# A change to a kernel

A Trainium2 kernel in raw Bass. Each change is traced through the code before it is run; then its result is given, and at the end why.

## The inputs

From the reference program:

~~~python
D_MODEL = 1024
BATCH = 1
SEQ = 256
DEPTH = 2
N_MIXERS = 2
SB_HEADS = 16
SB_HEAD_DIM = D_MODEL // SB_HEADS
SB_BLOCK = 128
RET_HEADS = 4
RET_QK_DIM = D_MODEL // RET_HEADS
RET_V_DIM = 2 * D_MODEL // RET_HEADS
RET_CHUNK = 128
ROPE_BASE = 10000.0
MLP_HIDDEN = 4 * D_MODEL
RMS_EPS = 1e-6
GN_EPS = 1e-6
N_SB_LAYERS = (DEPTH + N_MIXERS - 1) // N_MIXERS
N_RET_LAYERS = DEPTH // N_MIXERS
F32 = jnp.float32
N_A_LAYERS = DEPTH // 2
N_B_LAYERS = DEPTH - N_A_LAYERS
EPS = 1e-6
NEG_INF = -1e30
ROPE_THETA = 10000.0
GLA_HEADS = 4
GLA_DK = D_MODEL // (2 * GLA_HEADS)
GLA_DV = D_MODEL // GLA_HEADS
GLA_GATE_RANK = 16
GLA_TAU = 16.0
GLA_CHUNK = 64
GLA_IN = 2 * GLA_HEADS * GLA_DK + 2 * GLA_HEADS * GLA_DV + GLA_GATE_RANK
NSA_HEADS = 16
NSA_KV_HEADS = 4
NSA_GROUP = NSA_HEADS // NSA_KV_HEADS
NSA_HEAD_DIM = D_MODEL // NSA_HEADS
CMP_BLOCK = 32
CMP_STRIDE = 16
CMP_HIDDEN = 4 * NSA_HEAD_DIM
SEL_BLOCK = 64
SEL_TOPK = 16
WINDOW = 512
NSA_QCHUNK = 32
FFN_DIM = 2816
def setup_inputs(seed=0):
    out = dict(first_inputs(seed))
    for name, value in second_inputs(seed + 1).items():
        if name != "x":
            out[name + "_2"] = value
    return out
def setup_inputs(seed=0):
    import zlib
    import numpy as np
    out = dict(_drawn_inputs(seed))
    spreads = {}
    factors = {'norm_ffn_2': 3.129,
     'gla_norm_2': 4.837,
     'kv_norm_2': 8.0,
     'cmp_pe_k_2': 64.0,
     'cmp_pe_v_2': 64.0,
     'ffn_conv_b_2': 3.095,
     'norm_final_2': 8.678}
    for name, (base, spread) in spreads.items():
        noise = np.random.default_rng([zlib.crc32(name.encode()), seed]).standard_normal(out[name].shape)
        drawn = base * np.exp(spread * noise) if base else spread * noise
        out[name] = __import__('jax').numpy.asarray(drawn.astype(out[name].dtype))
    for name, factor in factors.items():
        out[name] = (out[name] * factor).astype(out[name].dtype)
    return out
~~~

## The kernel

This version passes the check below. Parts that the changes do not touch are left out, as marked.

~~~python
import numpy as np
import concourse.bass as bass
from concourse import mybir
F32 = mybir.dt.float32
F32R = mybir.dt.float32r
I32 = mybir.dt.int32
ALU = mybir.AluOpType
ACT = mybir.ActivationFunctionType
AX = mybir.AxisListType
T = 256
D = 1024
P = 128
TT = T // P
KT = D // P
# ... lines 15 to 25 left out
S_GAIN = 0
S_CONV = S_GAIN + GAINS * KT
# ... lines 28 to 33 left out
S_TOTAL = S_ID + P
N_LOW = KT * 16
N_GATE = KT * 48
# ... lines 37 to 49 left out
G_GLA = 112
# ... lines 51 to 54 left out
def build(nc, ws, small, narrow, tables, decay, rows, x_in, out):
    from contextlib import ExitStack
    ctx = ExitStack()
    with ctx:
# ... lines 59 to 65 left out
        x_hi, x_lo = sb("x_hi", [P, KT, T], F32R), sb("x_lo", [P, KT, T], F32R)
        y_hi, y_lo = sb("y_hi", [P, 12, T], F32R), sb("y_lo", [P, 12, T], F32R)
        n_hi, n_lo = sb("n_hi", [P, N_TOTAL], F32R), sb("n_lo", [P, N_TOTAL], F32R)
        sm = sb("sm", [P, S_TOTAL])
# ... lines 70 to 74 left out
        ps = ctx.enter_context(nc.psum_tensor("ps", [P, 8, 512], F32))
        ident = sm[:, S_ID:S_ID + P]
# ... lines 77 to 94 left out
        sb_q, sb_k, sb_v = region(0, KT, T), region(2048, KT, T), region(4096, TT, D)
        sb_e = region(8192, 3 * 2, 384).rearrange("p (s i) n -> p s i n", i=2)
        sb_s, sb_a = region(10496, 2, 2, 384), region(12032, 2, 2, 384)
        rt_q, rt_k = region(0, KT, T), region(2048, KT, T)
# ... lines 99 to 126 left out
        ns_q, ns_qr = region(11392, KT, T), region(13440, KT, T)
# ... lines 128 to 144 left out
        xT_hi, xT_lo = sem("xT_hi"), sem("xT_lo")
# ... lines 146 to 183 left out
        XT_OF = {0: 0, 1: 1, 2: 2, 3: 3, 5: 4, 6: 5, 7: 6, "7b": 7, 8: 8}
        WARM = {1: 2, 2: 2, 3: 2, 5: 7, 6: 2, 7: 2, 8: 2}
        GAIN_OF = {0: 0, 1: 1, 2: 2, 3: 3, 5: 4, 6: 5, 7: 6, "7b": 7, 8: 8}
# ... lines 187 to 239 left out
        def _(pool):
# ... lines 241 to 265 left out
            for u in range(8):
                dst = rt_q if u < 4 else rt_k
                v = dst[:, 2 * (u % 4):2 * (u % 4) + 2, :]
                a, b = rt_c[:, u % 2, :], rt_n[:, u % 2, :]
                pool.wait_ge(rt_u.freed, u + 1)
                gp.tensor_tensor(v[:, 0, :], a[:, 0:T], b[:, T:2 * T], ALU.subtract)
                gp.tensor_tensor(v[:, 1, :], b[:, 0:T], a[:, T:2 * T], ALU.add).then_inc(rt_qk, 1)
            for hd in range(RET_HEADS):
                pool.wait_ge(rt_ms, hd + 1)
                gp.tensor_tensor(rs8[:, 2 * hd:2 * hd + 2], ms8[:, 2 * hd:2 * hd + 2], power[:, 0:2], ALU.pow)\
                  .then_inc(rt_rs, 1)
            norm_power(3)
            norm_power(4)
            norm_power(5)
            pool.wait_ge(gl_mx, 1)
            for t in range(TT):
                r = gp.memset(gl_a[t][:, :, :], 0.0)
            r.then_inc(gl_az, 1)
            for j in range(8):
                n = 2 << j
                pool.wait_ge(gl_ex, j + 1)
                w, k = gl_level(gl_w[j], j)[:, :, 0:n // 2], gl_level(gl_k, j)[:, :, 0:n // 2]
                gp.tensor_tensor(w, w, k, ALU.mult).then_inc(gl_wk, 1)
            pool.wait_ge(row_in, 32)
            for t in range(TT):
                pool.wait_ge(gl_sl, t + 1)
                gp.tensor_tensor(gl_r[:, t, :], gl_r[:, t, :], rowg[:, :], ALU.mult).then_inc(gl_rg, 1)
            for t in range(TT):
                pool.wait_ge(gl_m, t + 1)
                gp.tensor_tensor(rs8[:, 4 * t:4 * t + 4], ms8[:, 4 * t:4 * t + 4], power[:, 0:4], ALU.pow)\
                  .then_inc(gl_p, 1)
            norm_power(6)
            def ffn(n):
                freed, ready, base, tap, sl, pr, hh = ffn_s[n]
                st = ffn_h[n]
                def up(c, turn):
                    for u in (2 * c, 2 * c + 1):
                        pool.wait_ge(sl, plus(u + 1, turn, 6))
                        gp.tensor_tensor(prod[:, u % 2, :], silu[:, u % 2, :], conv[:, u % 2, 1, :], ALU.mult)\
                          .then_inc(pr, 1)
                        pool.wait_ge(hh, plus(u + 1, turn, 6))
                        i = 4 * (c % 3) + u % 2
                        gp.tensor_tensor(y_lo[:, i, :], prod[:, u % 2, :], y_hi[:, i, :].bitcast(F32), ALU.subtract)\
                          .then_inc(ready, 1)
                st.run(pool, up, lambda c, turn: None)
# ... lines 311 to 317 stand in the diff
            pool.wait_ge(ns_xr, 2)
            rcos = tab[:, C_RCOS:C_RCOS + T].unsqueeze(1).broadcast_to([P, 2, T])
            for i in range(6):
                pool.wait_ge(ns_u.freed, 4 if i < 2 else 6 + i)
                dst, raw = (ns_t1[:, i, :, :], ns_k[:, i, :, :]) if i < 2 else \
                    (ns_qr[:, 2 * (i - 2):2 * (i - 2) + 2, :], ns_q[:, 2 * (i - 2):2 * (i - 2) + 2, :])
                gp.tensor_tensor(dst, raw, rcos, ALU.mult).then_inc(ns_cos, 1)
            for it in range(16):
                pool.wait_ge(ns_co, it + 1)
                for t in range(2):
                    v = ns_s[:, it % 3, :, P * t:P * t + P * (t + 1)]
                    f = ns_f[:, it % 2, :, t:t + 1].broadcast_to([P, 2, P * (t + 1)])
                    r = gp.tensor_tensor(v, v, f, ALU.mult)
                r.then_inc(ns_pr, 1)
            norm_power(8)
            ffn(1)
            norm_power(9)
        @block.tensor
        def _(pe):
            mm = nc.tensor.matmul
            def keep_clock(count):
                for _ in range(count):
                    mm(ps[:, 7, :], ident, sm[:, 0:512], start=True, stop=True, skip_group_check=True)
            def norm(n):
                if n in WARM:
                    keep_clock(WARM[n])
                for t in range(TT):
                    if n in XS_OF:
                        pe.wait_ge(xs_ready, 2 * XS_OF[n] + t + 1)
                    for k in range(KT):
                        r = nc.tensor.transpose(ps[:, 4 + k // 2, (k % 2) * T + t * P:(k % 2) * T + (t + 1) * P],
                                                xs[:, t, k * P:(k + 1) * P], ident)
# ... lines 350 to 357 stand in the diff
                mm(o, lh, rh, start=start, stop=False, skip_group_check=True)
                mm(o, lh, rl, start=False, stop=False, skip_group_check=True)
                return mm(o, ll, rh, start=False, stop=stop, skip_group_check=True)
            def transposed(g, u, freed, first=None, turn=None, each=0, units=0):
                split(g, turn, each)
                if u >= 3:
                    pe.wait_ge(freed, plus(u - 2, turn, units))
                s = g % RING
                for j in range(2):
                    for k in range(KT):
                        if first is not None and j == 0:
                            x_tiles(first, k)
                        c = k * 256 + j * P
                        r = mm3(ps[:, bank(u), j * T:(j + 1) * T], w_hi[:, s, c:c + P], w_lo[:, s, c:c + P],
                                x_hi[:, k, :], x_lo[:, k, :], k == 0, k == KT - 1)
                r.then_inc(done, 1)
            def natural(g, u, freed):
                for e in range(2):
                    split(g + e)
                    s = (g + e) % RING
                    for t in range(TT):
                        if e == 0 and u + t >= 3:
                            pe.wait_ge(freed, u + t - 2)
                        for k in range(4):
                            x = 4 * e + k
                            r = mm3(ps[:, bank(u + t), :], x_hi[:, x, t * P:(t + 1) * P], x_lo[:, x, t * P:(t + 1) * P],
                                    w_hi[:, s, k * 512:(k + 1) * 512], w_lo[:, s, k * 512:(k + 1) * 512],
                                    x == 0, x == KT - 1)
                    r.then_inc(done, 1)
            def accumulate(g, tiles, first, last, turn=None, each=0):
                split(g, turn, each)
                s = g % RING
                order = [(k, j) for k in range(2) for j in range(4)]
                for k, j in sorted(order, key=lambda kj: kj[1]) if last else order:
                    t, c = j // 2, k * D + (j % 2) * 512
                    r = mm3(ps[:, j, :], y_hi[:, tiles[k], t * P:(t + 1) * P], y_lo[:, tiles[k], t * P:(t + 1) * P],
                            w_hi[:, s, c:c + 512], w_lo[:, s, c:c + 512], first and k == 0, last and k == 1)
                    if last and (k, j) == (1, 1):
                        r.then_inc(half_done, 1)
                r.then_inc(done, 1)
            def hidden(n, st, freed, ready):
                def up(c, turn):
                    for i in range(2):
# ... lines 401 to 508 left out
            for k in range(KT):
                x_tiles(5, k)
                r = mm3(ps[:, 4, 0:T], n_hi[:, 16 * k:16 * k + P], n_lo[:, 16 * k:16 * k + P],
                        x_hi[:, k, :], x_lo[:, k, :], k == 0, k == KT - 1)
            r.then_inc(gl_pj, 1)
            for u in range(1, 5):
                transposed(G_GLA + u - 1, u, gl_u.freed)
            for i in range(2):
                pe.wait_ge(gl_u.freed, 5 + i - 2)
                for j in range(2):
                    c = S_ALPHA + (2 * i + j) * P
                    r = mm(ps[:, bank(5 + i), j * T:(j + 1) * T], sm[0:16, c:c + P], gl_low, start=True, stop=True)
                r.then_inc(gl_pj, 1)
            for c in range(4):
                natural(G_GLA + 4 + 2 * c, 7 + 2 * c, gl_u.freed)
# ... lines 524 to 552 left out
            for t in range(TT):
                pe.wait_ge(gl_yr, t + 1)
                for k in range(KT):
# ... lines 556 to 560 left out
            for i in range(4):
                accumulate(G_GLA + 12 + i, (2 * i, 2 * i + 1), i == 0, i == 3)
# ... lines 563 to 570 left out
            for k in range(KT):
                x_tiles("7b", k)
                c = N_LOW + 48 * k
                r = mm3(ps[:, bank(6), 0:T], n_hi[:, c:c + P], n_lo[:, c:c + P], x_hi[:, k, :], x_lo[:, k, :],
                        k == 0, k == KT - 1)
# ... lines 576 to 614 left out
            def ns_cmp_kv():
                pe.wait_ge(ns_hr, 3)
                for c in range(2):
                    r = mm(ps[:, 2, 384:448], sm[:, S_W2K + c * P:S_W2K + (c + 1) * P], ns_h[:, 2, c, :],
                           start=c == 0, stop=c == 1)
                r.then_inc(ns_kv, 1)
                for g in range(2):
                    for c in range(2):
                        r = mm(ps[:, 3, 384 + g * 64:384 + (g + 1) * 64], ns_hv[:, g, c, :],
                               sm[:, S_W2V + c * 64:S_W2V + (c + 1) * 64], start=c == 0, stop=c == 1)
# ... lines 625 to 690 left out
                ns_t_(it)
                if it == 0:
                    ns_hidden_t()
                if it == 3:
                    ns_cmp_kv()
                if it == 11:
                    ns_cmp_v()
            ns_pv_(15).then_inc(ns_o, 1)
            pe.wait_ge(ns_od, 4)
            for i in range(4):
                accumulate(G_NSA + 14 + i, (2 * i, 2 * i + 1), i == 0, i == 3)
            norm(8)
            hidden(8, ffn_h[1], ffn_s[1][0], ffn_s[1][1])
        @block.scalar
        def _(act):
            A = nc.scalar.activation
            steps = [0]
            act.dma_start(sm[:, :], small).then_inc(loaded, 16)
            act.dma_start(narrow_raw, narrow).then_inc(loaded, 16)
            act.dma_start(tab[:, :], tables[0]).then_inc(tab_in, 16)
            act.dma_start(rowg[:, :], rows[0:1, :].partition_broadcast(P)).then_inc(row_in, 16)
            def link(ins):
                steps[0] += 1
                ins.then_inc(act_step, 1)
                act.wait_ge(act_step, steps[0])
            def sumsq(n):
                for t in range(TT):
                    if n == 0:
                        act.wait_ge(x_loaded[t], 16)
                    else:
                        act.wait_ge(h_ready, H_AT[n] - (2 if n != 5 else 1) * (1 - t))
                    A(xs[:, t, :], h[:, t, :], ACT.Square, accum_out=ssq[:, t:t + 1]).then_inc(ss_ready, 1)
            def hi(g, turn=None, each=0):
                s = g % RING
                act.wait_ge(weights_in[s], 16 * (g // RING + 1) + (0 if turn is None else turn * (16 * each // RING)))
                A(w_hi[:, s, :], ring[:, s, :], ACT.Copy).then_inc(hi_ready, 1)
            def refill(g, turn=None, each=0):
                if g + RING < G_END:
                    act.wait_ge(done, plus(g + 1, turn, each))
                    hi(g + RING, turn, each)
            def norm_tiles(n):
                i = XT_OF[n]
                for b in range(4):
# ... lines 734 to 741 stand in the diff
                norm_tiles(n)
            def evac(u, g, dst, freed, func=ACT.Copy, scale=1.0, after=None):
                if after is not None:
                    act.wait_ge(freed, after)
                act.wait_ge(done, g + 1)
                A(dst, ps[:, bank(u), :], func, scale=scale).then_inc(freed, 1)
            def mlp(n):
                freed, ready, hh, sq = mlp_s[n]
                st = mlp_h[n]
                def up(c, turn):
                    for u in (2 * c, 2 * c + 1):
                        g = st.up(c) + u % 2
                        act.wait_ge(done, plus(g + 1, turn, st.each))
                        if u >= 2:
                            act.wait_ge(ready, plus(u - 1, turn, 6))
                        A(relu[:, u % 2, :], ps[:, bank(u), :], ACT.Relu).then_inc(freed, 1)
                        act.wait_ge(freed, plus(u + 1, turn, 6))
                        i = 4 * (c % 3) + 2 * (u % 2)
                        A(y_hi[:, i:i + 2, :], relu[:, u % 2, :].rearrange("p (a t) -> p a t", t=T), ACT.Square)\
                            .then_inc(hh, 1)
                        refill(g, turn, st.each)
                def down(c, turn):
                    for i in range(st.dn - (c == st.chunks - 1)):
                        refill(st.down(c) + i, turn, st.each)
                st.run(act, up, down)
            def ffn(n):
                freed, ready, base, tap, sl, pr, hh = ffn_s[n]
                st = ffn_h[n]
                col = S_CONV + n * FFN_TILES * 8
                def par(u, j, turn):
                    c = col + 8 * u + j
                    return sm[:, c:c + 1] if turn is None else sm[:, bass.ds(turn * 48 + c, 1)]
                def up(c, turn):
                    for u in (2 * c, 2 * c + 1):
                        g = st.up(c) + u % 2
                        act.wait_ge(done, plus(g + 1, turn, st.each))
                        if u >= 2:
                            act.wait_ge(ready, plus(u - 1, turn, 6))
                        for e in range(2):
                            r = A(conv[:, u % 2, e, :], ps[:, bank(u), e * T:(e + 1) * T], ACT.Identity,
                                  scale=par(u, 4 + e, turn), bias=par(u, 6 + e, turn))
                        r.then_inc(base, 1)
                        refill(g, turn, st.each)
                        act.wait_ge(freed, plus(u + 1, turn, 6))
                        A(silu[:, u % 2, :], conv[:, u % 2, 0, :], ACT.Silu).then_inc(sl, 1)
                        act.wait_ge(pr, plus(u + 1, turn, 6))
                        A(y_hi[:, 4 * (c % 3) + u % 2, :], prod[:, u % 2, :], ACT.Copy).then_inc(hh, 1)
# ... lines 789 to 798 left out
            A(n_hi[:, :], narrow_raw, ACT.Copy).then_inc(n_ready, 1)
            for u in range(8):
                if u == 4:
                    act.wait_ge(n_ready, 2)
                evac(u, G_SB + u, (sb_q if u < 4 else sb_k)[:, 2 * (u % 4):2 * (u % 4) + 2, :], sb_u.freed,
                     scale=0.125 if u < 4 else 1.0)
# ... lines 805 to 810 left out
            def sb_soft(p):
                e = sb_e[:, p % 3, :, :]
                act.wait_ge(sbc, p + 1)
                A(e, e, ACT.Exp).then_inc(sbe, 1)
                act.wait_ge(sbe, p + 1)
                A(e, e, ACT.Ln, bias=1.0).then_inc(sbl, 1)
            def sb_hi(p):
                act.wait_ge(sbo, p + 1)
                A(y_hi[:, p, :], ps[:, p % 2, 0:T], ACT.Copy).then_inc(y_h, 1)
            sb_soft(0)
            sb_soft(1)
            for p in range(8):
                act.wait_ge(sbt, p + 1)
                b = 2 + 2 * (p % 3)
                A(sb_a[:, p % 2, :, :], ps[:, b:b + 2, 0:384], ACT.Exp).then_inc(sbx, 1)
# ... lines 826 to 841 left out
            for c in range(8):
                refill(G_RET + 8 + 2 * c)
                for t in range(TT):
                    evac(8 + 2 * c + t, G_RET + 9 + 2 * c, (rt_v if c < 4 else rt_g)[:, t, (c % 4) * 512:(c % 4 + 1) * 512],
                         rt_u.freed, func=ACT.Copy if c < 4 else ACT.Silu, after=8 if c + t == 0 else None)
                refill(G_RET + 9 + 2 * c)
            for i in range(8):
                act.wait_ge(rt_rs, i // 2 + 1)
                v = rt_g[:, i % 2, (i // 2) * 512:(i // 2 + 1) * 512]
                A(v, v, ACT.Copy, scale=rs8[:, i:i + 1]).then_inc(rt_yr, 1)
            for g in range(10):
                if g < 8:
                    act.wait_ge(rt_tr, g + 1)
                    if g >= 6:
                        act.wait_ge(done, G_RET + 24 + g - 6 + 1)
                    i = 2 * g % 12
                    A(y_hi[:, i:i + 2, :], ps[:, 4 + g % 4, :].rearrange("p (a t) -> p a t", t=T), ACT.Copy)\
                        .then_inc(rt_ya, 1)
                if 2 <= g < 9:
                    refill(G_RET + 24 + g - 2)
            sumsq(3)
            refill(G_RET + 31)
            act.dma_start(tab[:, :], tables[2]).then_inc(tab_in, 16)
            norm_tiles(3)
            mlp(1)
            sumsq(4)
            refill(G_MLP[1] + 31)
            sumsq(5)
            act.dma_start(rowg[:, :], rows[1:2, :].partition_broadcast(P)).then_inc(row_in, 16)
            norm_tiles(5)
            for u in range(1, 5):
                dst = (gl_q if u < 3 else gl_k)[:, 2 * ((u - 1) % 2):2 * ((u - 1) % 2) + 2, :]
                evac(u, G_GLA + u - 1, dst, gl_u.freed, scale=P ** -0.5 if u < 3 else 1.0, after=1 if u == 1 else None)
                refill(G_GLA + u - 1)
            act.wait_ge(gl_x_r, 1)
            A(gl_l[:, :, :], gl_l[:, :, :], ACT.Exp).then_inc(gl_e, 1)
            act.wait_ge(gl_e, 1)
            A(gl_l[:, :, :], gl_l[:, :, :], ACT.Ln, bias=1.0).then_inc(gl_lg, 1)
            refill(G_GLA + 4)
            for j in range(8):
                w = gl_w[j][:, :, :]
                act.wait_ge(gl_df, j + 1)
                link(A(w, w, ACT.Abs))
                A(w, w, ACT.Exp, scale=-1.0 / 16.0).then_inc(gl_ex, 1)
                if j % 2 == 0:
                    c = (j // 2) % 2 * 512
# ... lines 888 to 898 stand in the diff
                for hd in range(GLA_HEADS):
                    r = A(junk[:, hd, :], ps[:, 4 + 2 * t + hd // 2, (hd % 2) * T:(hd % 2 + 1) * T], ACT.Square,
                          accum_out=ss8[:, 4 * t + hd:4 * t + hd + 1])
                r.then_inc(gl_s, 1)
# ... lines 903 to 910 stand in the diff
            act.dma_start(rowg[:, :], rows[2:3, :].partition_broadcast(P)).then_inc(row_in, 16)
            norm_tiles(6)
            ffn(0)
            norm(7, G_FFN[0] + 32)
            for u in range(2):
                act.wait_ge(done, G_NSA + u + 1)
                for o in range(2):
                    src = ps[64 * o:64 * o + 64, bank(u), :].rearrange("p (a t) -> p a t", t=T)
                    A(ns_raw[0:64, u, o:o + 3:2, :], src, ACT.Copy)
                    r = A(ns_raw[64:128, u, o:o + 3:2, 0:T - 1], src[:, :, 1:T], ACT.Copy)
                r.then_inc(ns_u.freed, 1)
                refill(G_NSA + u)
            for u in range(2, 4):
                evac(u, G_NSA + u, ns_k[:, u - 2, :, :], ns_u.freed)
                refill(G_NSA + u)
            refill(G_NSA + 4)
            for t in range(TT):
                evac(4 + t, G_NSA + 5, ns_v[:, t, :], ns_u.freed)
            norm_tiles("7b")
            refill(G_NSA + 5)
            act.wait_ge(ns_pj, 1)
            A(ns_gt[0:48, :], ps[0:48, bank(6), 0:T], ACT.Sigmoid).then_inc(ns_gtr, 1)
            act.wait_ge(ns_pj, 2)
            A(ns_gate[:, :, :], ps[:, bank(6), T:T + 128].rearrange("p (t n) -> p t n", n=64)[:, :, 0:48],
              ACT.Copy).then_inc(ns_u.freed, 1)
            for u in range(7, 11):
                evac(u, G_NSA - 1 + u, ns_q[:, 2 * (u - 7):2 * (u - 7) + 2, :], ns_u.freed, scale=0.125)
                refill(G_NSA - 1 + u)
                if u == 7:
                    for i in range(2):
                        act.wait_ge(ns_xf, i + 1)
                        A(ns_xh[:, i, :, :], ns_x[:, i, :, :], ACT.Copy).then_inc(ns_xhr, 1)
            for i in range(2):
                refill(G_NSA + 10 + 2 * i)
                act.wait_ge(done, G_NSA + 12 + 2 * i)
                A(ns_pre[0:60, i, :], ps[0:60, 2 + i, 0:256], ACT.Copy).then_inc(ns_prr, 1)
                if i == 0:
                    refill(G_NSA + 11)
            def ns_gelu_square():
                for i in range(2):
                    act.wait_ge(ns_hd, i + 1)
                    x = ps[:, 2 + i, 256:384].rearrange("p (c n) -> p c n", n=64)[:, :, 0:60]
                    A(ns_h[:, i, :, 0:60], x, ACT.Square).then_inc(ns_sq, 1)
            def ns_gelu_tanh():
                for i in range(2):
                    act.wait_ge(ns_u1, i + 1)
                    A(ns_h[:, i, :, 0:60], ns_h[:, i, :, 0:60], ACT.Tanh, scale=0.7978845608028654).then_inc(ns_th, 1)
            def ns_cmp_keys():
                act.wait_ge(ns_kv, 2)
                for o in range(2):
                    r = A(ns_kc[64 * o:64 * o + 64, :, CMP * o:CMP * o + CMP],
                          ps[64 * o:64 * o + 64, 2, 384:448].rearrange("p (a n) -> p a n", n=CMP), ACT.Copy, scale=0.5)
                r.then_inc(ns_kcr, 1)
            def ns_exp(it):
                act.wait_ge(ns_mx, it + 1)
                for i in range(2):
                    for t in range(2):
                        v = ns_s[:, it % 3, i, P * t:P * t + P * (t + 1)]
                        r = A(v, v, ACT.Exp, bias=ns_m[:, it % 2, i, t:t + 1], accum_out=ns_l[:, it % 2, i, t:t + 1])
                r.then_inc(ns_ex, 1)
            def ns_copy(it):
                act.wait_ge(ns_tp, it + 1)
                A(ns_p[:, it % 2, :, :], ps[:, 6:8, 0:384], ACT.Copy).then_inc(ns_tc, 1)
            ns_exp(0)
            for it in range(16):
                if it:
                    ns_copy(it - 1)
                if it == 4:
                    ns_cmp_keys()
                if it == 11:
                    act.wait_ge(ns_ct, 1)
                    A(ns_cp[:, :, :], ps[:, 7, :], ACT.Copy).then_inc(ns_cc, 1)
                if it + 1 < 16:
                    ns_exp(it + 1)
                if it == 1:
                    ns_gelu_square()
                if it == 2:
                    ns_gelu_tanh()
                if it == 7:
                    act.wait_ge(ns_ci, 1)
                    A(ns_cs[:, :, :, :], ns_cs[:, :, :, :], ACT.Exp).then_inc(ns_ce, 1)
                if it == 8:
                    refill(G_NSA + 13)
            ns_copy(15)
            act.wait_ge(ns_o, 1)
            for g in range(4):
                A(y_hi[:, 2 * g:2 * g + 2, :], ps[:, g, :].rearrange("p (a t) -> p a t", t=T), ACT.Copy)\
                    .then_inc(ns_oa, 1)
            for i in range(3):
                refill(G_NSA + 14 + i)
            norm(8, G_NSA + 17)
            ffn(1)
            sumsq(9)
        @block.vector
        def _(dve):
            V = nc.vector
            steps, residuals = [0], [0]
            def link(ins):
                steps[0] += 1
                ins.then_inc(dve_step, 1)
                dve.wait_ge(dve_step, steps[0])
            def mean_square(n, t):
                dve.wait_ge(ss_ready, 2 * n + t + 1)
                V.tensor_scalar(msq[:, t:t + 1], ssq[:, t:t + 1], 1.0 / D, EPS, ALU.mult, ALU.add).then_inc(ms_ready, 1)
            def lo(g, turn=None, each=0):
                s = g % RING
                dve.wait_ge(hi_ready, plus(g + 1, turn, each))
                V.tensor_tensor(w_lo[:, s, :], ring[:, s, :], w_hi[:, s, :].bitcast(F32), ALU.subtract).then_inc(lo_ready, 1)
            def refill(g, turn=None, each=0):
# ... lines 1020 to 1033 stand in the diff
                        mean_square(n, t)
                    dve.wait_ge(rstd_ready, 2 * n + t + 1)
                    V.tensor_scalar(xs[:, t, :], h[:, t, :], rstd[:, t:t + 1], None, ALU.mult).then_inc(xs_ready, 1)
            def norm(n, *late):
                scaled(n)
                norm_tiles(n)
                for g in late:
                    refill(g)
            def y_pair(i, b, ready):
                V.tensor_tensor(y_lo[:, i:i + 2, :], ps[:, b, :].rearrange("p (a t) -> p a t", t=T),
                                y_hi[:, i:i + 2, :].bitcast(F32), ALU.subtract).then_inc(ready, 1)
            def natural_norm(n, row, dst, ready):
                dve.wait_ge(row_in, 16 * (row + 1))
                for t in range(TT):
                    if t:
                        mean_square(n, t)
                    dve.wait_ge(rstd_ready, 2 * n + t + 1)
                    V.scalar_tensor_tensor(dst[:, t, :], h[:, t, :], rstd[:, t:t + 1], rowg[:, :],
                                           ALU.mult, ALU.mult).then_inc(ready, 1)
            def residual(n, g):
                for j in range(4):
                    if j == 0:
                        residuals[0] += 1
                        dve.wait_ge(half_done, residuals[0])
                    if j == 2:
                        mean_square(n, 0)
                        dve.wait_ge(done, g + 1)
                    v = h[:, j // 2, (j % 2) * 512:(j % 2 + 1) * 512]
                    V.tensor_tensor(v, ps[:, j, :], v, ALU.add).then_inc(h_ready, 1)
            def mlp(n):
                freed, ready, hh, sq = mlp_s[n]
                st = mlp_h[n]
                def up(c, turn):
                    for u in (2 * c, 2 * c + 1):
                        dve.wait_ge(freed, plus(u + 1, turn, 6))
                        v = relu[:, u % 2, :]
                        V.tensor_tensor(square[:, u % 2, :], v, v, ALU.mult).then_inc(sq, 1)
                        dve.wait_ge(sq, plus(u + 1, turn, 6))
                        dve.wait_ge(hh, plus(u + 1, turn, 6))
                        i = 4 * (c % 3) + 2 * (u % 2)
                        V.tensor_tensor(y_lo[:, i:i + 2, :], square[:, u % 2, :].rearrange("p (a t) -> p a t", t=T),
                                        y_hi[:, i:i + 2, :].bitcast(F32), ALU.subtract).then_inc(ready, 1)
                        refill(st.up(c) + u % 2, turn, st.each)
                def down(c, turn):
# ... lines 1078 to 1081 left out
            def ffn(n):
# ... lines 1083 to 1085 left out
                def par(u, j, turn):
                    c = col + 8 * u + j
                    return sm[:, c:c + 1] if turn is None else sm[:, bass.ds(turn * 48 + c, 1)]
                def up(c, turn):
                    for u in (2 * c, 2 * c + 1):
                        dve.wait_ge(base, plus(u + 1, turn, 6))
                        for e in range(2):
                            v = conv[:, u % 2, e, 1:T]
                            V.scalar_tensor_tensor(v, ps[:, bank(u), e * T:(e + 1) * T - 1], par(u, 2 + e, turn), v,
                                                   ALU.mult, ALU.add).then_inc(tap, 1)
                        dve.wait_ge(tap, plus(2 * u + 2, turn, 12))
                        for e in range(2):
                            v = conv[:, u % 2, e, 2:T]
                            r = V.scalar_tensor_tensor(v, ps[:, bank(u), e * T:(e + 1) * T - 2], par(u, e, turn), v,
                                                       ALU.mult, ALU.add)
# ... lines 1101 to 1115 left out
            V.tensor_tensor(n_lo[:, :], narrow_raw, n_hi[:, :].bitcast(F32), ALU.subtract).then_inc(n_ready, 1)
# ... lines 1117 to 1125 left out
            def out_copy(p):
                dve.wait_ge(y_h, p + 1)
                V.tensor_tensor(y_lo[:, p, :], ps[:, p % 2, 0:T], y_hi[:, p, :].bitcast(F32), ALU.subtract).then_inc(sbv, 1)
# ... lines 1129 to 1152 left out
            for u in range(8):
# ... lines 1154 to 1157 left out
                V.tensor_tensor(rt_c[:, u % 2, :].rearrange("p (a t) -> p a t", t=T), src, cos, ALU.mult)
                V.tensor_tensor(rt_n[:, u % 2, :].rearrange("p (a t) -> p a t", t=T), src, sin, ALU.mult)\
# ... lines 1160 to 1163 left out
            for hd in range(RET_HEADS):
                dve.wait_ge(rt_sc, hd + 1)
                c = 384 * hd
                V.tensor_tensor(rt_s[:, hd, :], ps[:, 4 + hd, 0:384], rt_decay[:, c:c + 384], ALU.mult).then_inc(rt_dec, 1)
            for i in range(8):
# ... lines 1169 to 1172 left out
                V.scalar_tensor_tensor(v, ps[:, i % 4, :], mv[:, i, 0:1], v, ALU.subtract, ALU.mult).then_inc(rt_of, 1)
# ... lines 1174 to 1177 left out
                    dve.wait_ge(rt_ya, g + 1)
                    y_pair(2 * g % 12, 4 + g % 4, rt_yd)
                if 2 <= g < 8:
                    refill(G_RET + 24 + g - 2)
            residual(3, G_RET + 31)
            norm(3, G_RET + 30, G_RET + 31)
            mlp(1)
            residual(4, G_MLP[1] + 31)
            natural_norm(4, 0, h, h_ready)
            mean_square(5, 0)
            norm(5, G_MLP[1] + 30, G_MLP[1] + 31)
            dve.wait_ge(gl_pj, 1)
            V.tensor_copy(gl_low, ps[0:16, 4, 0:T]).then_inc(gl_u.freed, 1)
            for g in range(4):
                refill(G_GLA + g)
            for i in range(2):
                dve.wait_ge(gl_pj, 2 + i)
                if i == 0:
                    dve.wait_ge(gl_u.freed, 5)
                for j in range(2):
                    c = 2 * i + j
                    r = V.tensor_scalar(gl_x[:, c, :], ps[:, bank(5 + i), j * T:(j + 1) * T],
                                        sm[:, S_BALPHA + c:S_BALPHA + c + 1], -1.0, ALU.add, ALU.mult)
                r.then_inc(gl_u.freed, 1)
            dve.wait_ge(gl_u.freed, 7)
            V.tensor_scalar(gl_l[:, :, :], gl_x[:, :, :], SOFT_CAP, None, ALU.min).then_inc(gl_x_r, 1)
            dve.wait_ge(gl_lg, 1)
            V.tensor_tensor(gl_x[:, :, :], gl_x[:, :, :], gl_l[:, :, :], ALU.max).then_inc(gl_mx, 1)
            dve.wait_ge(gl_mx, 1)
            for hd in range(GLA_HEADS):
                r = V.tensor_tensor_scan(gl_c[:, hd, :], gl_x[:, hd, :], gl_x[:, hd, :], 0.0, ALU.add, ALU.max)
            link(r)
            refill(G_GLA + 4)
            flat = gl_c[:, :, :].rearrange("p a t -> p (a t)")
            for j in range(8):
                n = 2 << j
                c = flat.rearrange("p (b n) -> p b n", n=n)
                V.tensor_tensor(gl_level(gl_w[j], j), c, c[:, :, n // 2 - 1:n // 2].broadcast_to([P, 4 * T // n, n]),
                                ALU.subtract).then_inc(gl_df, 1)
                if j in (2, 5):
                    refill(G_GLA + 4 + (j + 1) // 3)
            for j in range(8):
                n = 2 << j
# ... lines 1221 to 1227 stand in the diff
            for i in range(16):
                l, t = i // 2, i % 2
                dve.wait_ge(gl_lv, i + 1)
                if i >= 2:
                    dve.wait_ge(gl_cp, i - 1)
                m = tab[:, C_LEVEL + l * P:C_LEVEL + (l + 1) * P].bitcast(I32).unsqueeze(1).broadcast_to([P, 4, P])
                V.copy_predicated(gl_a[t][:, :, :], m, ps[:, i % 4, :].rearrange("p (a t) -> p a t", t=P))\
# ... lines 1235 to 1240 stand in the diff
                 .then_inc(gl_m, 1)
                dve.wait_ge(gl_p, t + 1)
                dve.wait_ge(gl_rg, t + 1)
                for hd in range(GLA_HEADS):
                    v = gl_r[:, t, hd * 256:(hd + 1) * 256]
                    r = V.scalar_tensor_tensor(v, ps[:, 4 + 2 * t + hd // 2, (hd % 2) * T:(hd % 2 + 1) * T],
                                               rs8[:, 4 * t + hd:4 * t + hd + 1], v, ALU.mult, ALU.mult)
                r.then_inc(gl_yr, 1)
# ... lines 1249 to 1256 stand in the diff
            residual(7, G_FFN[0] + 32)
            norm(7, G_FFN[0] + 32)
            dve.wait_ge(tab_in, 80)
            for g in range(5):
                refill(G_NSA + g)
            norm_tiles("7b")
            refill(G_NSA + 5)
            for i in range(2):
                dve.wait_ge(ns_u.freed, i + 1)
                for l in range(16):
                    o = ns_x[:, i, l, :].rearrange("p (a n) -> p a n", n=15)
                    pe_ = sm[:, S_PE + 16 * i + l:S_PE + 16 * i + l + 1]
                    r = V.tensor_scalar(o, ns_raw[:, i, :, 2 * l:2 * l + 16 * 14 + 1:16], pe_, None, ALU.add)
                r.then_inc(ns_xf, 1)
            refill(G_NSA + 6)
            for i in range(2):
                dve.wait_ge(ns_xhr, i + 1)
                V.tensor_tensor(ns_xl[:, i, :, :], ns_x[:, i, :, :], ns_xh[:, i, :, :].bitcast(F32), ALU.subtract)\
                 .then_inc(ns_xr, 1)
            for g in range(7, 10):
                refill(G_NSA + g)
            dve.wait_ge(ns_xr, 2)
            V.memset(ns_kc[:, :, :], 0.0)
            link(V.memset(ns_h[:, 2:4, :, :], 0.0))
            rsin = tab[:, C_RSIN:C_RSIN + T].unsqueeze(1).broadcast_to([P, 2, T])
            def ns_sin(i):
                dve.wait_ge(ns_pj, 3 + i)
                dve.wait_ge(ns_u.freed, 11 + i)
                V.tensor_tensor(ns_t2[:, :, :], ps[:, bank(11 + i), :].rearrange("p (a t) -> p a t", t=T), rsin,
                                ALU.mult).then_inc(ns_u.freed, 1)
                dve.wait_ge(ns_u.freed, 12 + i)
                dve.wait_ge(ns_cos, i + 1)
            for i in range(2):
                ns_sin(i)
                for o in range(2):
                    for d in range(2):
                        r = V.tensor_tensor(ns_kd[d][64 * d:64 * d + 64, i, o:o + 3:2, :],
                                            ns_t1[64 * o:64 * o + 64, i, :, :], ns_t2[64 * o:64 * o + 64, :, :], ALU.add)
                r.then_inc(ns_kdr, 1)
                dve.wait_ge(ns_kdr, i + 1)
            for i in range(4):
                ns_sin(2 + i)
                v = ns_qr[:, 2 * i:2 * i + 2, :]
# ... lines 1300 to 1303 left out
            def ns_gelu_inner():
                for i in range(2):
# ... lines 1306 to 1308 left out
                    link(V.tensor_scalar(a, a, 0.044715, 1.0, ALU.mult, ALU.add))
                    V.tensor_tensor(a, x, a, ALU.mult).then_inc(ns_u1, 1)
            def ns_gelu():
                for i in range(2):
                    dve.wait_ge(ns_th, i + 1)
                    o = ns_h[:, 2 + i, :, :].rearrange("p c (a n) -> p c a n", n=CMP)
                    for c in range(2):
                        x = ps[:, 2 + i, 256 + c * 64:256 + c * 64 + 60].rearrange("p (a n) -> p a n", n=15)
                        r = V.scalar_tensor_tensor(o[:, c, :, 0:15],
                                                   ns_h[:, i, c, 0:60].rearrange("p (a n) -> p a n", n=15),
                                                   1.0, x, ALU.add, ALU.mult)
# ... lines 1320 to 1327 left out
            def ns_cmp_values():
                dve.wait_ge(ns_kv, 2)
                for g in range(2):
                    V.tensor_tensor(ns_vbd[:, g, :, :],
                                    ps[:, 3, 384 + g * 64:384 + (g + 1) * 64].unsqueeze(1).broadcast_to([P, 8, 64]),
                                    tab[:, C_BD:C_BD + 8].unsqueeze(2).broadcast_to([P, 8, 64]), ALU.mult).then_inc(ns_vr, 1)
# ... lines 1334 to 1345 left out
            def ns_cmp_shift():
                dve.wait_ge(ns_cqa, 1)
                link(V.tensor_reduce(cm, c3, AX.X, ALU.max))
                V.tensor_tensor(c3, c3, cm.unsqueeze(2).broadcast_to([P, 32, CMP]), ALU.subtract).then_inc(ns_ci, 1)
            def ns_cmp_p():
# ... lines 1351 to 1353 left out
                link(V.tensor_tensor(ns_cl[:, :, :], ns_cl[:, :, :], ns_gate[:, :, 0:16], ALU.mult))
                for t in range(TT):
                    r = V.tensor_tensor(ns_cs[:, t, :, :], ns_cs[:, t, :, :], cmask(C_CMUL, t), ALU.mult)
                link(r)
                V.tensor_tensor(c3, c3, cl.unsqueeze(2).broadcast_to([P, 32, CMP]), ALU.mult).then_inc(ns_cpr, 1)
# ... lines 1359 to 1371 left out
            def ns_coef(it):
# ... lines 1373 to 1377 left out
                V.tensor_tensor(f, f, g, ALU.mult).then_inc(ns_co, 1)
# ... lines 1379 to 1448 left out
def kernel(**inputs):
# ... lines 1450 to 1453 left out
    def cols(w, c):
        ws.append(w[:, c].reshape(KT, P, 256).transpose(1, 0, 2).reshape(P, PIECE))
# ... lines 1456 to 1506 left out
    for g, v in enumerate((a["g_mix"][0], a["g_mlp"][0], a["g_mix"][1], a["g_mlp"][1], a["norm_mix_2"][0],
                           a["norm_ffn_2"][0], a["kv_norm_2"], a["norm_mix_2"][1], a["norm_ffn_2"][1])):
        small[:, S_GAIN + g * KT:S_GAIN + (g + 1) * KT] = v.reshape(KT, P).T
# ... lines 1510 to 1521 left out
    narrow = np.concatenate([a["gla_w_in_2"][0][:, 3072:3088].reshape(KT, P, 16).transpose(1, 0, 2).reshape(P, -1),
                             win[:, D:D + 48].reshape(KT, P, 48).transpose(1, 0, 2).reshape(P, -1),
# ... lines 1524 to 1535 left out
~~~

## The check

Each version is built for the chip and then run in the instruction-level simulator with its race detector on. The run must end, and the outputs must be finite and agree with the reference within bounds. A version can fail by a data race, a semaphore race, a deadlock, NaN or inf, wrong values, a read of memory that it has not written, or a refusal by the build. The simulator fills memory that was never written with NaN and refuses most reads of bytes that still belong to an earlier tile. The race detector takes semaphore waits and drains, with what follows from them, as order. Queue order serves between TensorE's matmuls and transposes, except in the row-tile case below; on another engine it does not order a compute instruction's write after an earlier compute instruction's read, whatever the distance. It also counts as data races, when nothing orders them, two engines on one PSUM bank and 32-partition quadrant, reads included; two matmuls from different row tiles of one tiling mode into one bank and quadrant; and two Pool instructions in which different Q7 cores both read or both write the same 16 partitions, the cores being counted from each operand's start partition. A wait on an engine's compute instruction covers its earlier compute instructions. Most reads of SBUF or PSUM bytes last written under another tensor's name are refused, padding included.

## Change 1, to the kernel above

~~~diff
--- before.py
+++ after.py
@@ -311,7 +311,7 @@
             ffn(0)
             norm_power(7)
             pool.wait_ge(tab_in, 80)
-            pool.wait_ge(xT_lo, 4 * XT_OF["7b"] + 4)
+            pool.wait_ge(xT_lo, KT * XT_OF["7b"] + KT)
             for d in range(2):
                 gp.memset(ns_kd[d][64 - 64 * d:128 - 64 * d, :, :, :], 0.0).then_inc(ns_kz, 1)
             pool.wait_ge(ns_kz, 2)
@@ -350,8 +350,7 @@
                         if t == 1 and k % 2 == 1:
                             r.then_inc(xt_done, 1)
             def x_tiles(n, k):
-                if k % 2 == 0:
-                    pe.wait_ge(xT_lo, 4 * XT_OF[n] + k // 2 + 1)
+                pe.wait_ge(xT_lo, KT * XT_OF[n] + k + 1)
             def split(g, turn=None, each=0):
                 pe.wait_ge(lo_ready, plus(g + 1, turn, each))
             def mm3(o, lh, ll, rh, rl, start, stop):
@@ -734,8 +733,8 @@
                     act.wait_ge(xt_done, 4 * i + b + 1)
                     for k in (2 * b, 2 * b + 1):
                         c = S_GAIN + GAIN_OF[n] * KT + k
-                        r = A(x_hi[:, k, :], ps[:, 4 + b, (k % 2) * T:(k % 2 + 1) * T], ACT.Copy, scale=sm[:, c:c + 1])
-                    r.then_inc(xT_hi, 1)
+                        A(x_hi[:, k, :], ps[:, 4 + b, (k % 2) * T:(k % 2 + 1) * T], ACT.Copy, scale=sm[:, c:c + 1])\
+                            .then_inc(xT_hi, 1)
             def norm(n, g):
                 sumsq(n)
                 refill(g)
@@ -888,11 +887,13 @@
                     for t in range(TT):
                         evac(7 + j + t, G_GLA + 5 + j, (gl_v if j < 4 else gl_r)[:, t, c:c + 512], gl_u.freed,
                              after=7 if j + t == 0 else None)
-                if j < 7:
+                if j < 4:
                     refill(G_GLA + 5 + j)
             for t in range(TT):
                 act.wait_ge(gl_u.freed, 15)
                 A(gl_r[:, t, :], gl_r[:, t, :], ACT.Silu).then_inc(gl_sl, 1)
+            refill(G_GLA + 9)
+            refill(G_GLA + 10)
             for t in range(TT):
                 act.wait_ge(gl_o, t + 1)
                 junk = (gl_c, gl_w[0])[t]
@@ -903,8 +904,8 @@
             for g in range(4):
                 act.wait_ge(gl_tr, g + 1)
                 A(y_hi[:, 2 * g:2 * g + 2, :], ps[:, g, :].rearrange("p (a t) -> p a t", t=T), ACT.Copy).then_inc(gl_ya, 1)
-            for i in range(3):
-                refill(G_GLA + 12 + i)
+            for i in range(4):
+                refill(G_GLA + 11 + i)
             sumsq(6)
             refill(G_GLA + 15)
             act.dma_start(tab[:, :], tables[3]).then_inc(tab_in, 16)
@@ -1020,14 +1021,12 @@
                 if g + RING < G_END:
                     lo(g + RING, turn, each)
             def norm_tiles(n):
-                i = XT_OF[n]
-                for b in range(4):
-                    dve.wait_ge(xT_hi, 4 * i + b + 1)
-                    for k in (2 * b, 2 * b + 1):
-                        c = S_GAIN + GAIN_OF[n] * KT + k
-                        r = V.scalar_tensor_tensor(x_lo[:, k, :], ps[:, 4 + b, (k % 2) * T:(k % 2 + 1) * T],
-                                                   sm[:, c:c + 1], x_hi[:, k, :].bitcast(F32), ALU.mult, ALU.subtract)
-                    r.then_inc(xT_lo, 1)
+                for k in range(KT):
+                    dve.wait_ge(xT_hi, KT * XT_OF[n] + k + 1)
+                    c = S_GAIN + GAIN_OF[n] * KT + k
+                    V.scalar_tensor_tensor(x_lo[:, k, :], ps[:, 4 + k // 2, (k % 2) * T:(k % 2 + 1) * T],
+                                           sm[:, c:c + 1], x_hi[:, k, :].bitcast(F32), ALU.mult, ALU.subtract)\
+                     .then_inc(xT_lo, 1)
             def scaled(n):
                 for t in range(TT):
                     if t:
@@ -1221,7 +1220,7 @@
                 dve.wait_ge(gl_ex, j + 1)
                 w, q = gl_level(gl_w[j], j)[:, :, n // 2:n], gl_level(gl_q, j)[:, :, n // 2:n]
                 V.tensor_tensor(w, w, q, ALU.mult).then_inc(gl_wr, 1)
-                if j < 5:
+                if j < 2:
                     refill(G_GLA + 7 + j)
             dve.wait_ge(tab_in, 64)
             dve.wait_ge(gl_az, 1)
@@ -1235,6 +1234,8 @@
                  .then_inc(gl_cp, 1)
             dve.wait_ge(gl_lv, 17)
             V.tensor_copy(gl_across, ps[:, 0, :].rearrange("p (a t) -> p a t", t=P)).then_inc(gl_cp, 1)
+            refill(G_GLA + 9)
+            refill(G_GLA + 10)
             for t in range(TT):
                 dve.wait_ge(gl_s, t + 1)
                 V.tensor_scalar(ms8[:, 4 * t:4 * t + 4], ss8[:, 4 * t:4 * t + 4], 1.0 / 256, EPS, ALU.mult, ALU.add)\
@@ -1249,8 +1250,8 @@
             for g in range(4):
                 dve.wait_ge(gl_ya, g + 1)
                 y_pair(2 * g, g, gl_yd)
-            for i in range(2):
-                refill(G_GLA + 12 + i)
+            for i in range(3):
+                refill(G_GLA + 11 + i)
             residual(6, G_GLA + 15)
             norm(6, G_GLA + 14, G_GLA + 15)
             ffn(0)
~~~

### Trace

1. The hunks, in order.
 - Pool: the `xT_lo` wait before the `ns_kd` memsets goes from `4 * XT_OF["7b"] + 4` to `KT * XT_OF["7b"] + KT`.
 - TensorE `x_tiles`: one wait for every k instead of one per pair.
 - ScalarE `norm_tiles`: `xT_hi` is raised after every k (banks 4 to 7 read, `x_hi` written).
 - ScalarE GLA loop: refills 5..8 stay in the j loop, 9 and 10 follow the Silu pair.
 - ScalarE after the `y_hi` copies: refills 11..14 replace 12..14.
 - VectorE `norm_tiles`: waits on `xT_hi` and raises `xT_lo` for every k (banks 4 to 7 read, `x_lo` written).
 - VectorE GLA loop: only refills 7 and 8 remain; 9 and 10 follow the `gl_across` copy; 11..13 replace 12, 13 after `y_pair`.
 No shape or allocation changes.

2. Semaphore totals. KT = D // P = 8. Each norm now raises `xT_hi` by 8 and `xT_lo` by 8, where it was 4 and 4. For the norm with index i, `x_tiles` waits for 8i+1 at k=0, 8i+4 at k=3 and 8i+8 at k=7. VectorE raises exactly those values in k order. For "7b" the index is 7, so Pool waits for 64, which is the end of that norm. The printed producers and consumers agree. Any further wait on these semaphores inside left-out lines cannot be checked.

3. Does `x_lo` at k still depend on a finished `x_hi` at k? VectorE runs `dve.wait_ge(xT_hi, KT * XT_OF[n] + k + 1)` and ScalarE raises once per k on the writing instruction itself. At n=0, k=0 the value 1 means that `x_hi[:, 0, :]` is written. The data dependency closes.

4. What does ScalarE touch while VectorE runs k=0? In norm 0, ScalarE's b=0 trip waits `xt_done` 1 and issues k=0, `ps[:, 4, 0:256]`, raising `xT_hi` to 1, then k=1, `ps[:, 4, 256:512]`, raising it to 2. No wait stands between the two. VectorE's k=0 waits for `xT_hi` >= 1 and reads `ps[:, 4 + 0, 0:256]`, which is bank 4, partitions 0 to 127.
 So VectorE's k=0 read and ScalarE's k=1 read are both released by ScalarE's k=0. Neither waits for the other: ScalarE never waits on `xT_lo` here, and VectorE needs only 1, not 2. Both use bank 4 in all four quadrants.
 The old code placed the increment after the second k of a bank, so VectorE entered bank 4 only after ScalarE had left it. In the new code that order is gone.

5. Is a pair of reads on disjoint columns harmless? The Trainium skill's PSUM page says that two different engines on one bank and quadrant collide, ScalarE read against VectorE read included, whether the bytes coincide or the columns are disjoint. The check counts reads too. A middle trip repeats it: k=4 on VectorE waits for 5 and reads bank 6, columns 0:256, while ScalarE's k=5 reads bank 6, columns 256:512. At the last bank, VectorE k=6 (value 7) meets ScalarE k=7 in bank 7. For odd k, VectorE waits for ScalarE's second read of the bank, and ScalarE's next read is in the next bank, so odd k alone is clean. The even ones form a PSUM bank conflict, in every norm that calls `norm_tiles`.

6. TensorE against bank 4. In GLA, `x_tiles(5, 0)` now waits for 8*4+1 = 33 only, then the first `mm3` writes `ps[:, 4, 0:T]`. VectorE's k=1 read of bank 4, columns 256:512, raises `xT_lo` to 34, and the first matmuls do not wait for that. So TensorE may write bank 4 while VectorE reads it. ScalarE has finished k=0 by then, and its k=1 is likewise not covered by 33. This is a second conflict of the same kind, later in the program. The 7b path writes `bank(6)`, whose definition is left out.

7. Could the moved refills deadlock first? The definition of RING is left out. The loop indexing gives a hint: weight slots stay fixed across turns, ffn has 33 pieces over 11 chunks (9 per three-chunk turn), and mlp has 32 over 8 chunks of 4 (12 per turn), which suits RING = 3. Refill g then prepares piece g+3.
 ScalarE at j=6 evacuates after `done` G_GLA+12, so piece 11 must be finished. Piece 11 comes from refill 8: ScalarE j=3, VectorE j=1 of its second loop. ScalarE's refill 8 needs piece 8 done. Piece 8 is c=2, u=11, and its unit waits are `freed` 9 and 10. Evacuations at j=0 give 8 and 9, at j=2 give 10 and 11. No cycle.

8. The later pieces, under the same RING. Refills 9 and 10 on ScalarE wait for `done` G_GLA+10 and +11, already reached when Silu sees `gl_u.freed` 15, whose final evacuations wait for +12. They prepare pieces 12 and 13. VectorE's 9 and 10 come after `gl_across`, before its mean-square work.
 `accumulate` of piece 12 needs VectorE's refill 9, which precedes the `gl_yr` work. Piece 14 comes from refill 11, ready after the `y_hi` copies and `y_pair`. Piece 15 comes from refill 12, which needs `done` +13, that is, accumulate of piece 12. VectorE then runs refill 13 (`done` +14 through ScalarE's `hi`) before `residual(6, ...)`, and accumulate of piece 13 needs none of that residual. ScalarE's refill 14 needs piece 14 done, also independent. Each refill number appears once and ascending on both engines. No hang shows.

9. Legality. The operands keep the same shapes as before: ScalarE reads PSUM and writes float32r SBUF, and VectorE takes one tensor input from PSUM plus one from SBUF. VectorE's `4 + k // 2` names the same banks 4 to 7 as `4 + b`. No new memory is read. Nothing here stops the build.

10. Weighing. The step 4 conflict occurs at the very first norm, needs no unusual timing because ScalarE's k=1 is queued directly behind k=0, and no wait separates it from VectorE's k=0. It is missing order rather than a chance schedule. Step 6 adds a later conflict of the same kind. The refill moves and counts close. The forecast is a data race, first on PSUM bank 4 between ScalarE and VectorE in the first `norm_tiles`.

Verdict before the run: it fails with a data race (chance of passing: 3 in 100).

### Result

The version failed with a data race.

~~~text
PsumBankConflict: PSUM bank conflict (core 0): DVE READ(ps) and the earlier Activation READ(ps) both use PSUM bank 4, partitions 0-31, and nothing orders them: the earlier instruction is Activation instruction #9 and engine DVE is only synchronized with Activation instructions through #8.
Prior Instruction I-7602 : ACT Activation out=[dt.float32r@x_hi_set+256:[[2048, 128], [1, 256]]] in=[dt.float32@ps_set+2304:[[4096, 128], [1, 256]], 0, dt.float32@sm_set+1:[[1484, 128], [1, 1]], 0] func=ActivationFunctionType.Copy  update:S[xT_hi]++1
Current Instruction I-9477 : DVE TensorScalarPtr wait:S[xT_hi]>=1 out=[dt.float32r@x_lo_set:[[2048, 128], [1, 256]]] in=[dt.float32@ps_set+2048:[[4096, 128], [1, 256]], dt.float32@sm_set:[[1484, 128], [1, 1]], dt.float32@x_hi_set:[[2048, 128], [1, 256]]] op0=AluOpType.mult reverse0=False op1=AluOpType.subtract reverse1=False apply_transpose=False is_tensor_scalar_addr=False is_scalar_tensor_tensor=True is_tensor_tensor_scan=False negate_second_output=False  update:S[xT_lo]++1
~~~

## Trying a fix

Step 4 found it: DVE I-9477 waits `xT_hi`>=1 and reads bank 4, while Activation #9, I-7602, reads its other half and DVE is synchronized only through #8. VectorE must wait for both reads of a bank; step 6's first matmul must likewise wait for VectorE's second read.

~~~diff
--- before.py
+++ after.py
@@ -351,5 +351,5 @@
                             r.then_inc(xt_done, 1)
             def x_tiles(n, k):
-                pe.wait_ge(xT_lo, KT * XT_OF[n] + k + 1)
+                pe.wait_ge(xT_lo, KT * XT_OF[n] + max(k, 1) + 1)
             def split(g, turn=None, each=0):
                 pe.wait_ge(lo_ready, plus(g + 1, turn, each))
@@ -1023,5 +1023,5 @@
             def norm_tiles(n):
                 for k in range(KT):
-                    dve.wait_ge(xT_hi, KT * XT_OF[n] + k + 1)
+                    dve.wait_ge(xT_hi, KT * XT_OF[n] + 2 * (k // 2) + 2)
                     c = S_GAIN + GAIN_OF[n] * KT + k
                     V.scalar_tensor_tensor(x_lo[:, k, :], ps[:, 4 + k // 2, (k % 2) * T:(k % 2 + 1) * T],
~~~

VectorE enters each bank only after ScalarE's second read there, and TensorE starts only after VectorE has left bank 4. Each norm still raises both semaphores by 8, so the counts hold and ScalarE waits for nothing new. The moved refills close if RING is likely 3. What remains is a left-out wait still counting by fours, or a left-out `bank` that puts early matmuls in banks 5 to 7. Both look unlikely, so a pass is expected. Chance of passing: 85 in 100.

The patched version passed the check.

The run confirms that the patched counts close and the bank conflict is gone; the patched version was not run on a chip. The patch cures the fault and keeps the `xT_lo` raise for every k. It gives up VectorE's start on a bank between ScalarE's two reads. Raising `xT_hi` once per bank, with its waits counted by fours again, would give the same order; that was not run. The `x_tiles` hunk was not tested alone, and "likely 3" is a guess at left-out `RING`.

## Why change 1 failed

The deciding rule is one bank and quadrant for one engine at a time, reads included. The check states it, and so does the Trainium skill's PSUM page, where colliding readers mostly get wrong data. Before the change, one raise per bank, on ScalarE's second read, protected these lines. On a chip the results would be at risk wherever the two reads overlap in time; this kernel was not run on one.

The trace in hindsight. The forecast was right. Step 4 decided it, and step 5 supplied the rule.

One clause in step 4 is inexact: both reads "are both released by ScalarE's k=0". By semaphore only VectorE's read is; ScalarE's k=1 is released by the same `xt_done` wait as k=0.

Step 6's second conflict was not reached by the failing run. In the patched version `x_tiles(5, 0)` waits for 8\*4+1+1 = 34, which is raised on VectorE's second read of bank 4.

Steps 7 and 8 rest on a guessed RING = 3. The patched version keeps those refill moves and passed, which settles the doubt about a hang for the simulator only.

To carry over. When a semaphore increment is moved from once per PSUM bank to once per half bank, check whether the producing engine's next access to that bank and quadrant, read or write, is ordered with the consumer it now releases early, since accesses of two engines there collide, reads of disjoint columns included.
